# A change to a kernel

A Trainium2 kernel in Tile. Each change is traced through the code before it is run; then its result is given, and at the end why.

## The inputs

From the reference program:

~~~python
D_MODEL = 1024
BATCH = 1
SEQ = 128
DEPTH = 1
DEC_BATCH = 1
DEC_SEQ = 2048
PAST_LEN = 128
GRID_W = 64
D_MIX = D_MODEL
A_W = D_MIX // 4
B_W = D_MIX // 4
B_GROUPS = 4
B_HD = B_W // B_GROUPS
CHUNK = 128
C_W = D_MIX // 2
C_HEADS = 8
C_HD = C_W // C_HEADS
WIN_ROWS = 8
WIN_COLS = 16
Q_BLOCK = WIN_COLS
K_BLOCK = 2 * WIN_COLS
N_COL_BLOCKS = GRID_W // Q_BLOCK
CONV_K = 3
ALPHA = (2 * DEPTH) ** 0.25
BETA = (8 * DEPTH) ** -0.25
ATTN_SCALE = C_HD ** -0.5
NEG_INF = -1e30
_BRANCH_WIDTHS = (A_W, A_W, A_W, A_W, B_W, B_W, B_W, C_W, C_W, C_W, C_W)
IN_W = sum(_BRANCH_WIDTHS)
SPLIT_POINTS = tuple(sum(_BRANCH_WIDTHS[:i + 1]) for i in range(len(_BRANCH_WIDTHS) - 1))
kernel_name = "hybrid_dit_conv_gmlp_natten_step"
_first_inputs = setup_inputs
_narrow_inputs = setup_inputs
~~~

The reference program's inputs, by name, type and shape:

~~~text
x_prompt: float32 [1, 128, 1024]
x_sample: float32 [1, 2048, 1024]
cache_k: float32 [1, 1, 128, 8, 64]
cache_v: float32 [1, 1, 128, 8, 64]
c: float32 [1, 1024]
c_ctx: float32 [1024]
w_ada: float32 [1, 1024, 3072]
b_ada: float32 [1, 3072]
w_in: float32 [1, 1024, 3840]
conv_w: float32 [1, 3, 256]
gmlp_ln_g: float32 [1, 256]
gmlp_ln_b: float32 [1, 256]
w_spatial: float32 [1, 4, 128, 128]
b_spatial: float32 [1, 4, 128]
rpb: float32 [1, 8, 15, 31]
w_out: float32 [1, 1024, 1024]
ln_g: float32 [1, 1024]
ln_b: float32 [1, 1024]
~~~

## The kernel

This version passes the check below. Parts that the changes do not touch are left out, as marked.

~~~python
import heapq
from contextlib import ExitStack
import numpy as np
import concourse.bass as bass
import concourse.tile as tile
import concourse.bass_isa as bass_isa
from concourse import mybir
from concourse.masks import make_identity
from concourse._compat import with_exitstack
F32 = mybir.dt.float32
F32R = mybir.dt.float32r
F16 = mybir.dt.float16
# ... lines 13 to 16 left out
AX = mybir.AxisListType
PSUM = bass.MemoryType.PSUM
DRAM = bass.MemoryType.DRAM
P = 128
D = 1024
KB = 8
LAT = 2048
CTX = 128
TOK = LAT + CTX
NT = TOK // P
HEADS = 8
ALPHA = 2.0 ** 0.25
EPS = 1e-5
TILES = [(0, 512), (512, 512), (1024, 512), (1536, 512), (2048, 128)]
XA, BA, CA, GA, U0, V0, GB = 0, 256, 512, 768, 1024, 1280, 1536
# ... lines 32 to 37 stand in the diff
RSL = 767
RSP = 1008
RB_ROW0 = [0, 4, 12, 20]
RB_NROW = [11, 15, 15, 12]
COL0 = [0, 8, 24, 32]
UNITS = [(rb, j) for rb in range(4) for j in range(4)]
# ... lines 44 to 60 left out
def hybrid_step(ctx: ExitStack, tc: tile.TileContext, x_prompt, x_sample, cache_k, cache_v, c, c_ctx,
                w_ada, b_ada, w_in, conv_w, gln_g, gln_b, w_sp, b_sp, rpb, w_out, ln_g, ln_b, masks,
                y_prompt, y_sample, new_k, new_v):
    nc = tc.nc
    V, S, G, PE, SP = nc.vector, nc.scalar, nc.gpsimd, nc.tensor, nc.sync
    def open_pool(name, bufs=1, **kw):
        g = tc.tile_pool(name=name, bufs=bufs, **kw)
        return g, g.__enter__()
# ... lines 69 to 71 left out
    dram = ctx.enter_context(tc.tile_pool(name="scr", bufs=1, space=DRAM))
# ... lines 73 to 75 left out
    y_d = dram.tile([8, P, TOK], F32, name="y_d")
    g_d = dram.tile([4, D], F32, name="g_d")
    cons = ctx.enter_context(tc.tile_pool(name="cons", bufs=1, side="left"))
# ... lines 79 to 82 left out
    yst = ctx.enter_context(tc.tile_pool(name="yst", bufs=2, side="left"))
# ... lines 84 to 94 left out
        V.tensor_scalar(out=b, in0=bound, scalar1=floor, scalar2=None, op0=ALU.max)
        V.tensor_scalar(out=b.bitcast(I32), in0=b.bitcast(I32), scalar1=0x7F800000, scalar2=None,
                        op0=ALU.bitwise_and)
        V.tensor_scalar(out=inv, in0=b, scalar1=2.0 ** -14, scalar2=None, op0=ALU.mult)
        V.reciprocal(out=s, in_=inv)
# ... lines 100 to 113 left out
        V.tensor_scalar(out=t.bitcast(I32), in0=v.bitcast(I32), scalar1=1, scalar2=None,
                        op0=ALU.logical_shift_right)
        V.tensor_scalar(out=y.bitcast(I32), in0=t.bitcast(I32), scalar1=-1, scalar2=0x5F3759DF,
                        op0=ALU.mult, op1=ALU.add)
# ... lines 118 to 121 left out
    def w_dma(pool, c0, n, tag):
        st = pool.tile([P, KB, n], F32, name="wstage", tag=tag)
        SP.dma_start(out=st, in_=w_in[0, :, c0:c0 + n].rearrange("(k p) f -> p k f", p=P))
        return dict(st=st)
    def w_absmax(d, am):
        V.tensor_reduce(out=am, in_=d["st"], op=ALU.max, apply_absolute_value=True, axis=AX.XY)
# ... lines 128 to 136 left out
    def w_split(d, w, pool_engine):
        st, s = d.pop("st"), d["s"]
# ... lines 139 to 142 left out
        else:
            S.activation(out=w[:, 0], in_=st, func=AF.Copy, scale=s)
            V.scalar_tensor_tensor(out=w[:, 1], in0=st, scalar=s, in1=w[:, 0], op0=ALU.mult, op1=ALU.subtract)
# ... lines 146 to 149 left out
    xg, xp = open_pool("xphase", side="right")
    mg, modp = open_pool("modp", side="left")
    pg, bps = open_pool("bps", bufs=2, space=PSUM)
    def src_rows(i):
        return x_sample[0, i * P:(i + 1) * P, :] if i < NT - 1 else x_prompt[0]
    xn_t = {}
    def x_load(i):
        xt = xp.tile([P, D], F32, name="xt", bufs=8)
        SP.dma_start(out=xt, in_=src_rows(i))
        xn_t[i] = xt
    def x_stats(i, mv):
        st = xp.tile([P, 2, 6], F32, name="bst", bufs=2)
        for q in range(2):
            V.bn_stats(out=st[:, q, :], in_=xn_t[i][:, q * 512:(q + 1) * 512])
        V.bn_aggr(out=mv[:, 0:2], in_=st)
    def ln_chain(mv):
        V.tensor_scalar(out=mv[:, :, 1], in0=mv[:, :, 1], scalar1=EPS, scalar2=None, op0=ALU.add)
        rsqrt(mv[:, :, 1], mv[:, :, 2], mv[:, :, 3])
        V.scalar_tensor_tensor(out=mv[:, :, 3], in0=mv[:, :, 0], scalar=-1.0, in1=mv[:, :, 2], op0=ALU.mult, op1=ALU.mult)
    def x_seed(mv):
        v, y, t = mv[:, :, 1], mv[:, :, 2], mv[:, :, 3]
        V.tensor_scalar(out=v, in0=v, scalar1=EPS, scalar2=None, op0=ALU.add)
        V.tensor_scalar(out=t.bitcast(I32), in0=v.bitcast(I32), scalar1=1, scalar2=None, op0=ALU.logical_shift_right)
        V.tensor_scalar(out=y.bitcast(I32), in0=t.bitcast(I32), scalar1=-1, scalar2=0x5F3759DF, op0=ALU.mult, op1=ALU.add)
    def x_chain(mv):
        v, y, t = mv[:, :, 1], mv[:, :, 2], mv[:, :, 3]
        for _ in range(3):
            G.tensor_tensor(out=t, in0=y, in1=y, op=ALU.mult)
# ... lines 178 to 187 stand in the diff
    SP.dma_start(out=sc[:, :, 1], in_=c_ctx.rearrange("(k p) -> p k", p=P))
    bt = modp.tile([16, P], F32, name="bt")
    SP.dma_start(out=bt, in_=b_ada[0, 0:2 * D].rearrange("(b p) -> b p", p=P))
    S.activation(out=sct, in_=sc, func=AF.Tanh, scale=0.5)
    V.tensor_scalar(out=sct, in0=sct, scalar1=0.5, scalar2=0.5, op0=ALU.mult, op1=ALU.add)
    V.tensor_tensor(out=sc, in0=sc, in1=sct, op=ALU.mult)
    sc4 = cons.tile([P, KB, 4], F32R, name="sc4")
    S.activation(out=sc4[:, :, 0:2], in_=sc, func=AF.Copy)
    V.tensor_tensor(out=sc4[:, :, 2:4], in0=sc, in1=sc4[:, :, 0:2].bitcast(F32), op=ALU.subtract)
    wB = {}
    UG = {"u0": U0, "g0": GB, "u1": U0 + P, "g1": GB + P}
    was = {}
    def ada_dma(part, k):
        was[part, k] = modp.tile([P, D], F32, name="wa", bufs=WA_BUFS)
        SP.dma_start(out=was[part, k], in_=w_ada[0, k * P:(k + 1) * P, part * D:(part + 1) * D])
    for k in range(KB):
        ada_dma(0, k)
        if k == 0:
            x_load(NT - 1)
    wB["v"] = w_dma(brA, V0, 256, "z")
    x_load(0)
    for k in range(KB):
        ada_dma(1, k)
        if k == 5:
            wB["u0"] = w_dma(wr, UG["u0"], P, "wring")
        elif k == 6:
            wB["g0"] = w_dma(wr, UG["g0"], P, "wring")
    x_load(1)
    wB["u1"] = w_dma(wr, UG["u1"], P, "wring")
    wB["g1"] = w_dma(wst, UG["g1"], P, "wstage")
    wsp = tmpA.tile([P, 4, P], F32, name="wsp", tag="cvt", bufs=2)
    SP.dma_start(out=wsp, in_=w_sp[0].rearrange("g p q -> p g q"))
    gln = xp.tile([P, 256], F32, name="gln")
    bln = xp.tile([P, 256], F32, name="bln")
    SP.dma_start(out=gln, in_=gln_g[0:1, :].broadcast_to([P, 256]))
    SP.dma_start(out=bln, in_=gln_b[0:1, :].broadcast_to([P, 256]))
    bsb = xp.tile([P, 2, P], F32, name="bsb")
    for g in range(4):
        SP.dma_start(out=bsb[64 * (g % 2):64 * (g % 2) + 64, g // 2, :],
                     in_=b_sp[0, g:g + 1, :].broadcast_to([64, P]))
# ... lines 228 to 233 left out
    V.tensor_scalar(out=bT[:, 8:16], in0=bT[:, 8:16], scalar1=1.0, scalar2=None, op0=ALU.add)
    modT = cons.tile([P, 16, 2], F32, name="modT")
    mvp = cons.tile([P, 2, 4], F32, name="mvp")
# ... lines 237 to 244 left out
        V.tensor_tensor(out=modT[:, sl], in0=mT, in1=bT[:, sl].rearrange("p (b o) -> p b o", o=1).to_broadcast([P, 8, 2]), op=ALU.add)
    for part in range(2):
        ps = [bps.tile([P, 512], F32, name="m4ps", tag=t, bufs=b) for t, b in ((("pj", 3), ("pj", 3)), (("pj", 3), ("sps", 1)))[part]]
        for k in range(KB):
# ... lines 249 to 255 left out
            if (part, k) == (1, 1):
                mod_part(0)
                w_max(wB["v"])
                w_split(wB["v"], xp.tile([P, 2, KB, 256], F16, name="wB", bufs=4), False)
            if (part, k) == (1, 4):
                x_stats(0, mvp[:, 1])
                x_seed(mvp[:, 1:2])
                x_chain(mvp[:, 1:2])
                for h in range(2):
                    tp = bps.tile([P, 512], F32, name="tp", tag="tp")
                    for j in range(4):
                        PE.transpose(tp[:, j * P:(j + 1) * P], xn_t[NT - 1][:, (4 * h + j) * P:(4 * h + j + 1) * P], ident)
                    tp16.append(tp)
        m4s[part] = modp.tile([2, 2, 512], F32, name="m4", bufs=2)
        S.activation(out=m4s[part][:, 0], in_=ps[0][0:2, :], func=AF.Copy)
        V.tensor_copy(m4s[part][:, 1], ps[1][0:2, :])
    mod_part(1)
    mm = col(2)
    V.tensor_reduce(out=mm[:, 0:1], in_=modT[:, 0:8, :], op=ALU.max, apply_absolute_value=True, axis=AX.XY)
    V.tensor_reduce(out=mm[:, 1:2], in_=modT[:, 8:16, :], op=ALU.max, apply_absolute_value=True, axis=AX.XY)
    mm = all_max(mm, 2)
    b1, b2 = col(), col()
    V.scalar_tensor_tensor(out=b1, in0=mm[:, 1:2], scalar=32.0, in1=mm[:, 0:1], op0=ALU.mult, op1=ALU.add)
    s_h, inv_h = pow2(b1, 1e-20)
    V.tensor_scalar(out=modT, in0=modT, scalar1=s_h, scalar2=None, op0=ALU.mult)
    close_pool(mg)
    hg, hp_ = open_pool("hp", side="left")
    h_hi = hp_.tile([P, KB, TOK], F16, name="h_hi")
    h_lo = hp_.tile([P, KB, TOK], F16, name="h_lo")
    def transposed(t0, n, k0, g):
        tp = bps.tile([P, 512], F32, name="tp", tag="tp")
        for k in range(k0, k0 + g):
            for i in range(n // P):
                o = (k - k0) * n + i * P
                PE.transpose(tp[:, o:o + P], xn_t[t0 // P + i][:, k * P:(k + 1) * P], ident)
        return tp
    def make_h(t0, n, k0, g, tp=None):
# ... lines 293 to 298 stand in the diff
            a = slice((k - k0) * n, (k - k0 + 1) * n)
            S.activation(out=hf[:, a], in_=tp[:, a], func=AF.Identity, scale=modT[:, 8 + k, m:m + 1],
                         bias=modT[:, k, m:m + 1])
        hv = hf[:, 0:g * n].rearrange("p (g n) -> p g n", g=g)
        hi = h_hi[:, k0:k0 + g, t0:t0 + n]
        def to_hi():
            V.tensor_copy(hi, hv)
# ... lines 306 to 313 stand in the diff
    side = []
    acc = [0.0]
# ... lines 316 to 324 stand in the diff
            heapq.heappop(events)[2]()
        if not side:
            return
        acc[0] += ns
# ... lines 329 to 338 stand in the diff
    def proj(ps, w, mov, n):
        for k in range(KB):
            for i, (a, b) in enumerate(((0, h_hi), (0, h_lo), (1, h_hi))):
                PE.matmul(out=ps, lhsT=w[:, a, k, :], rhs=mov(b, k), start=(k == 0 and i == 0),
                          stop=(k == KB - 1 and i == 2))
# ... lines 344 to 346 left out
    def tokproj(ps, w, i):
        for k in range(KB):
            for q, (a, b) in enumerate(((h_hi, 0), (h_hi, 1), (h_lo, 0))):
                PE.matmul(out=ps, lhsT=a[:, k, i * P:(i + 1) * P], rhs=w[:, b, k, :],
                          start=(k == 0 and q == 0), stop=(k == KB - 1 and q == 2))
                tick(256 / 2.4)
    def gate(ps, wd, n, pool, nm):
        th = pool.tile([P, 512], F32, name=nm, tag=nm)
        S.activation(out=th[:, :n], in_=ps, func=AF.Tanh, scale=wd["ch"])
        V.scalar_tensor_tensor(out=th[:, :n], in0=th[:, :n], scalar=1.0, in1=ps, op0=ALU.add, op1=ALU.mult)
        return th
    wV = []
    def dma_wv(p):
        wV.append(w_dma(brA, VV0 + 256 * p, 256, "z"))
    def split_wv(p):
        w_split(wV[p], xp.tile([P, 2, KB, 256], F16, name="wV", tag="wB", bufs=4), False)
        w_scale(wV[p])
    jobs = []
    for hp in range(4):
        jobs += [("q", hp, Q0 + P * hp), ("k", hp, K0 + P * hp), ("gc", hp, GC + P * hp)]
        cb = hp // 2
        if hp % 2 == 0:
            jobs += [("xa", cb, XA + P * cb), ("ca", cb, CA + P * cb)]
        else:
            jobs += [("ba", cb, BA + P * cb), ("ga", cb, GA + P * cb)]
# ... lines 372 to 383 left out
        SP.dma_start(out=bass.AP(tensor=rs_d.tensor, offset=rs_d.offset + h * P * RSP,
                                 ap=[[16 * RSP + 32, 8], [RSP + 1, 16], [1, RSL]]),
                     in_=bass.AP(tensor=rp_d.tensor, offset=rp_d.offset + h * RP, ap=[[0, 8], [0, 16], [1, RSL]]))
    V.tensor_tensor(out=b2, in0=mm[:, 1:2], in1=mm[:, 0:1], op=ALU.add)
    V.tensor_scalar(out=b2, in0=b2, scalar1=1024.0, scalar2=None, op0=ALU.mult)
    BT = [(LAT, 128), (0, 128), (128, 128), (256, 256), (512, 256), (768, 256), (1024, 512), (1536, 512)]
    wug = {"u": xp.tile([P, 2, KB, 256], F16, name="wB", bufs=4), "g": xp.tile([P, 2, KB, 256], F16, name="wB", bufs=4)}
    uam = [col(2), col(2)]
    def ug_max(cb):
        w_max(wB["u%d" % cb], wB["g%d" % cb], am=uam[cb])
    def ug_split(cb):
        u, g = wB["u%d" % cb], wB["g%d" % cb]
        w_split(u, wug["u"][:, :, :, cb * P:cb * P + P], False)
        w_split(g, wug["g"][:, :, :, cb * P:cb * P + P], cb == 1)
# ... lines 398 to 400 left out
        g["cu"] = mul(g["ch"], u["c"])
    wspT = xp.tile([P, 4, P], F32, name="wspT")
    cv_sb = xp.tile([P, 512], F32, name="cv_sb")
    ckm = col(2)
    def prep_consts():
        wst_ps = bps.tile([P, 4, P], F32, name="wst_ps", tag="tp")
        for g in range(4):
            PE.transpose(wst_ps[:, g, :], wsp[:, g, :], ident)
        S.activation(out=wspT, in_=wst_ps, func=AF.Copy)
    def load_cache():
        SP.dma_start(out=conv_sb[:, 0, :], in_=conv_w[0, :, 0:P].rearrange("t p -> p t"))
        SP.dma_start(out=conv_sb[:, 1, :], in_=conv_w[0, :, P:2 * P].rearrange("t p -> p t"))
        SP.dma_start(out=cv_sb, in_=cache_v[0, 0].rearrange("t h d -> t (h d)"))
        ck_sb = tmpA.tile([P, 512], F32, name="ck_sb", tag="cvt", bufs=2)
        SP.dma_start(out=ck_sb, in_=cache_k[0, 0].rearrange("t h d -> t (h d)"))
        rp_sb = xp.tile([HEADS, RP], F32, name="rp_sb", tag="ug", bufs=2)
        G.memset(rp_sb, 0.0)
        SP.dma_start(out=rp_sb[:, 144:144 + 480].rearrange("h (r c) -> h r c", c=PITCH)[:, :, 0:31], in_=rpb[0])
        SP.dma_start(out=rp_d, in_=rp_sb)
        return ck_sb
# ... lines 421 to 440 stand in the diff
        make_h(LAT, P, 4 * j, 4, tp16[j])
    w_scale(wB["v"])
# ... lines 443 to 450 stand in the diff
        xs = [(BT[ti + 2][0] + i * P) // P for i in range(BT[ti + 2][1] // P)] if ti + 2 < len(BT) else []
        for i in {0: (7,), 1: (8,), 2: (9,), 3: (10, 11), 4: (12, 13), 5: (14, 15)}.get(ti, ()):
            x_load(i)
        if ti == 2:
            ck_sb = load_cache()
        est = 24 * nb * 107 + 96 * n / 2.4
        if ti == 3:
            post(0.3 * est, lambda: cache_max(ck_sb))
            dma_wv(0)
        if ti == 6:
            post(0.3 * est, lambda: w_max(wV[0]))
            post(0.5 * est, lambda: split_wv(0))
            post(0.7 * est, lambda: dma_wv(1))
        if ti == 7:
            job_dma(0)
            post(0.2 * est, lambda: w_max(wV[1]))
        if ti + 1 < len(BT):
            n0, nn = BT[ti + 1]
# ... lines 469 to 487 stand in the diff
            vps = bps.tile([P, 256], F32, name="vps", tag="vps")
            tokproj(vps, wB["v"]["w"], t0 // P + i)
            S.activation(out=vraw[:, i], in_=vps, func=AF.Copy, scale=wB["v"]["c"])
            if ti == 0:
                ug_max(1)
                ug_split(1)
                prep_consts()
            def v_stats(i=i, vraw=vraw, mv=mv):
# ... lines 496 to 510 stand in the diff
        ug = xp.tile([P, 2, 512], F32, name="ug", bufs=2)
# ... lines 512 to 525 stand in the diff
        if k < KB:
            gws[k] = xp.tile([P, D], F32, name="wa", tag="xt", bufs=8)
            SP.dma_start(out=gws[k], in_=w_ada[0, k * P:(k + 1) * P, 2 * D:3 * D])
    def gate_block(k):
        if k > 0:
            ws = gws.pop(k - 1)
            for g in range(2):
                for q in range(2):
                    PE.matmul(out=gps4[g], lhsT=sc4[:, k - 1, :], rhs=ws[q][:, g * 512:(g + 1) * 512],
                              start=(k == 1 and q == 0), stop=(k == KB and q == 1))
        if k < KB:
            wh = xp.tile([P, D], F32R, name="wah", tag="xt", bufs=8)
            wl = xp.tile([P, D], F32R, name="wal", tag="xt", bufs=8)
            S.activation(out=wh, in_=gws[k], func=AF.Copy)
            V.tensor_tensor(out=wl, in0=gws[k], in1=wh.bitcast(F32), op=ALU.subtract)
            gws[k] = wh, wl
        gate_dma(k + 2)
    def gate_end():
        gba = xp.tile([4, D], F32, name="gba", tag="xt", bufs=8)
        G.memset(gba, 0.0)
        SP.dma_start(out=gba[0:2], in_=b_ada[0:1, 2 * D:3 * D].broadcast_to([2, D]))
        for g in range(2):
            V.tensor_tensor(out=gba[:, g * 512:(g + 1) * 512], in0=gps4[g], in1=gba[:, g * 512:(g + 1) * 512], op=ALU.add)
        SP.dma_start(out=g_d, in_=gba)
    gate_dma(0)
    gate_dma(1)
    for k in range(KB + 1):
        side.append(lambda k=k: gate_block(k))
    side.append(gate_end)
    side.append(lambda: job_max(0))
    side.append(lambda: job_split(0))
    side.append(lambda: job_dma(1))
    for h in range(HEADS):
        side.append(lambda h=h: skew_bias(h))
    side.append(lambda: job_max(1))
    side.append(lambda: job_split(1))
    side.append(lambda: job_dma(2))
    acc[0] = 0.0
    period[0] = 3000.0
    cam = all_max(ckm, 2)
    v_ctx = cons.tile([P, 4, 256], F16, name="v_ctx")
    v_pr = cons.tile([P, 4, 256], F16, name="v_pr")
# ... lines 568 to 570 left out
        V.tensor_scalar(out=b, in0=am, scalar1=b2, scalar2=1.02, op0=ALU.mult, op1=ALU.mult)
        return b
    def prep_v(p):
        b = bound(wV[p]["am"])
        V.tensor_tensor(out=b, in0=b, in1=cam[:, 1:2], op=ALU.max)
        s_v, iv = pow2(b, 1.0)
        inv_v.append(iv)
        wV[p]["cv"] = mul(wV[p]["c"], s_v)
        hv = v_ctx[:, 2 * p:2 * p + 2, :]
        cvs = cv_sb[:, 256 * p:256 * p + 256].rearrange("t (a b) -> t a b", a=2)
        S.activation(out=hv[:, :, 0:P], in_=cvs, func=AF.Copy, scale=s_v)
        V.scalar_tensor_tensor(out=hv[:, :, P:256], in0=cvs, scalar=s_v, in1=hv[:, :, 0:P], op0=ALU.mult, op1=ALU.subtract)
    prep_v(0)
    prep_v(1)
# ... lines 585 to 592 stand in the diff
                vt = xp.tile([P, 2, 256], F16, name="vt", bufs=3)
            else:
                vt = v_pr[:, 2 * p:2 * p + 2, :]
            pv2 = vps.rearrange("t (a b) -> t a b", a=2)
            S.activation(out=vt[:, :, 0:P], in_=pv2, func=AF.Copy, scale=cv)
            V.scalar_tensor_tensor(out=vt[:, :, P:256], in0=pv2, scalar=cv, in1=vt[:, :, 0:P], op0=ALU.mult, op1=ALU.subtract)
            if i < NT - 1:
                SP.dma_start(out=v_d[i * P:(i + 1) * P, 2 * p:2 * p + 2, :], in_=vt)
            else:
                nv = xp.tile([P, 256], F32, name="nv", tag="hf", bufs=2)
                S.activation(out=nv, in_=vps, func=AF.Copy, scale=wV[p]["c"])
                SP.dma_start(out=new_v[0, 0, :, 4 * p:4 * p + 4, :].rearrange("t h d -> t (h d)"), in_=nv)
    flush()
    close_pool(pg)
    close_pool(xg)
    ag, ap = open_pool("attn", side="right")
    pg, aps = open_pool("aps", bufs=1, space=PSUM)
    QS = ap.tile([P, 2, TOK], F16, name="QS")
    KH = ap.tile([P, 2, TOK + CTX], F16, name="KH")
    KL = ap.tile([P, 2, TOK + CTX], F16, name="KL")
    VW = ap.tile([P, 8, 4, 256], F16, name="VW")
    sgc = ap.tile([P, TOK], F32, name="sgc")
    TB = ap.tile([P, 4, 608], F32, name="TB")
    PH = ap.tile([P, 3, 2 * 640], F16, name="PH")
    msk = ap.tile([P, MASK_N], BF16, name="msk")
    SP.dma_start(out=msk, in_=masks)
    G.memset(TB, 0.0)
    G.memset(PH, 0.0)
    z = brA.tile([P, 2180], F32, name="z", tag="z")
    G.memset(z, 0.0)
# ... lines 623 to 631 left out
    def gather_v(hp):
        for j in range(4):
            for r in range(4):
                src = bass.AP(tensor=v_d.tensor, offset=v_d.offset + (r * 64 + COL0[j]) * 1024 + hp * 256,
                              ap=[[1024, 32], [4 * 64 * 1024, 8], [1, 256]])
                SP.dma_start(out=VW[r * 32:(r + 1) * 32, :, j, :], in_=src)
    raws = {}
    def load_raw(hp):
        for h in range(2):
            r = ap.tile([P, RAWN], F32, name="raw%d" % h)
            SP.dma_start(out=r, in_=rs_d[2 * hp + h, :, 239:239 + RAWN])
            raws[h] = r
    st_ = {}
    def scale_raw(sig):
        for h in range(2):
            G.tensor_scalar(out=raws[h], in0=raws[h], scalar1=sig, scalar2=1.0, op0=ALU.mult, op1=ALU.mult)
    def tslot(u):
        rb, j = UNITS[u]
        return 2 * ((rb * 3 + (0, 1, 1, 2)[j]) % 2)
    def make_tables(u):
        if u >= 16:
            return
        rb, j = UNITS[u]
        if j == 2:
            return
        n = 32 * RB_NROW[rb]
        off = 144 + (0 if rb == 0 else -128) + (0, -8, -8, -16)[j]
        mo = MASK_OFF[(0, 1, 1, 2)[rb]] + n * (0, 1, 1, 2)[j]
        for h in range(2):
# ... lines 661 to 689 stand in the diff
                    rb, j = UNITS[u]
                    nr = RB_NROW[rb]
                    n = 32 * nr
                    q = QS[:, h, u * P:(u + 1) * P]
                    for i, kk in enumerate((KH, KL)):
                        PE.matmul(out=s[:, 0, 384:512], lhsT=q, rhs=kk[:, h, TOK:TOK + CTX], start=(i == 0), stop=(i == 1))
                    for i, kk in enumerate((KH, KL)):
                        win = kk[:, h, RB_ROW0[rb] * 64:(RB_ROW0[rb] + nr) * 64].rearrange("p (r c) -> p r c", c=64)
                        PE.matmul(out=s[:, 1, 0:n], lhsT=q, rhs=win[:, :, COL0[j]:COL0[j] + 32], start=(i == 0), stop=(i == 1))
                else:
                    n = 0
# ... lines 701 to 746 stand in the diff
                if ch == 0:
                    vt, kk = (v_ctx if u < 16 else v_pr)[:, hp, :], P
                else:
                    rb, j = UNITS[u]
                    vt, kk = VW[:, RB_ROW0[rb] // 4 + ch - 1, j, :], min(P, n - (ch - 1) * P)
                for i, (a, b) in enumerate(((0, 0), (0, 1), (1, 0))):
                    for h in range(2):
# ... lines 754 to 759 stand in the diff
                    self.ys = yst.tile([P, 8, 64], F32, name="yc", tag="yst")
                V.scalar_tensor_tensor(out=self.ys[:, :, j * 16:j * 16 + 16], in0=o.rearrange("p (r c) -> p r c", c=16),
                                       scalar=st_["cpv"], in1=sgc[:, u * P:(u + 1) * P].rearrange("p (r c) -> p r c", c=16),
                                       op0=ALU.mult, op1=ALU.mult)
                if j == 3:
                    SP.dma_start(out=y_d[4 + hp, :, rb * 512:(rb + 1) * 512], in_=self.ys.rearrange("p r c -> p (r c)"))
            else:
# ... lines 767 to 789 stand in the diff
        kind, idx, _ = jobs[cidx]
        wd = wj[cidx]
        w = wd["w"]
        if kind == "q":
            if idx == 0:
# ... lines 795 to 805 left out
        if kind == "ba":
# ... lines 807 to 810 left out
            def conv(ti):
                if ti >= len(TILES):
                    return
                t0, n = TILES[ti]
                zb = t0 + (0 if t0 < LAT else 1)
                ct = tmpA.tile([P, 512], F32, name="cvt", bufs=2)
                for q in range(3):
                    o = ct if q == 0 else tmpA.tile([P, 512], F32, name="c2")
                    G.tensor_scalar(out=o[:, :n], in0=z[:, zb + q:zb + q + n], scalar1=conv_sb[:, idx, q:q + 1], scalar2=1.0,
                                    op0=ALU.mult, op1=ALU.mult)
                    if q:
                        G.tensor_tensor(out=ct[:, :n], in0=ct[:, :n], in1=o[:, :n], op=ALU.add)
                cvts[ti] = ct
            conv(0)
        for ti, (t0, n) in enumerate(TILES):
# ... lines 826 to 856 left out
            elif kind == "k":
# ... lines 858 to 863 left out
                if ti == 0:
                    cps = aps.tile([P, P], F32, name="cps", tag="o")
                    PE.transpose(cps, ckt, ident)
                    for h in range(2):
                        a = slice(64 * h, 64 * h + 64)
                        S.activation(out=KH[a, h, TOK:], in_=cps[a], func=AF.Copy, scale=s_k[a])
                        V.scalar_tensor_tensor(out=KL[a, h, TOK:], in0=cps[a], scalar=s_k[a], in1=KH[a, h, TOK:],
                                               op0=ALU.mult, op1=ALU.subtract)
                if ti == 4:
                    rng = (2048, TOK + CTX)
                    kp = tmpA.tile([P, P], F32, name="kp", tag="th")
                    S.activation(out=kp, in_=ps, func=AF.Copy, scale=wd["c"])
                    def put_k(kp=kp, idx=idx):
                        kps = aps.tile([P, P], F32, name="kps", tag="o")
                        PE.transpose(kps, kp, ident)
                        kpt = tmpA.tile([P, P], F32, name="kpt", tag="c2")
                        S.activation(out=kpt, in_=kps, func=AF.Copy)
                        SP.dma_start(out=new_k[0, 0, :, 2 * idx:2 * idx + 2, :].rearrange("t h d -> t (h d)"), in_=kpt)
                    later.append(put_k)
# ... lines 883 to 887 left out
            elif kind == "gc":
                while later:
                    later.pop()()
                S.activation(out=sgc[:, t0:t0 + n], in_=ps, func=AF.Tanh, scale=wd["ch"])
                V.scalar_tensor_tensor(out=sgc[:, t0:t0 + n], in0=sgc[:, t0:t0 + n], scalar=1.0, in1=ps, op0=ALU.add, op1=ALU.mult)
            elif kind == "xa":
                S.activation(out=zr(t0, n), in_=ps, func=AF.Copy, scale=wd["c"])
            elif kind == "ca":
                V.scalar_tensor_tensor(out=zr(t0, n), in0=ps, scalar=wd["c"], in1=zr(t0, n), op0=ALU.mult, op1=ALU.mult)
            if ti == 0:
                job_max(cidx + 2)
            elif ti == 1:
                job_split(cidx + 2)
                job_dma(cidx + 3)
            if kind == "q" and ti == 3:
# ... lines 903 to 909 stand in the diff
        if kind == "k":
            sig = mul(s_q, s_k, const=8.0)
            st_["isig"] = mul(inv_q, inv_k, const=0.125)
            scale_raw(sig)
# ... lines 914 to 937 stand in the diff
    SP.dma_start(out=bet, in_=ln_b[0:1, :].broadcast_to([P, D]))
    gts = []
    for m in range(2):
        g_ = o2.tile([P, D], F32, name="gt%d" % m)
        SP.dma_start(out=g_, in_=g_d[m:m + 1, :].broadcast_to([P, D]))
        g2 = o2.tile([P, D], F32, name="g2", tag="r", bufs=3)
# ... lines 944 to 969 stand in the diff
        yh, xt = yhs.pop(i), xts.pop(i)
        ps = ops.tile([P, 2, 512], F32, name="ps")
        for f in range(2):
            for k in range(KB):
                for q, (a, b) in enumerate(((0, 0), (0, 1), (1, 0))):
                    PE.matmul(out=ps[:, f, :], lhsT=yh[:, a, k, :], rhs=wo[:, b, k, f * 512:(f + 1) * 512],
                              start=(k == 0 and q == 0), stop=(k == KB - 1 and q == 2))
        r = o2.tile([P, D], F32, name="r", bufs=3)
        st = o2.tile([P, 2, 6], F32, name="ost", bufs=2)
        gt = gts[0 if i < NT - 1 else 1]
        for f in range(2):
            a = slice(f * 512, (f + 1) * 512)
            V.tensor_tensor(out=r[:, a], in0=ps[:, f, :], in1=gt[:, a], op=ALU.mult)
            V.scalar_tensor_tensor(out=r[:, a], in0=xt[:, a], scalar=ALPHA, in1=r[:, a], op0=ALU.mult, op1=ALU.add)
            V.bn_stats(out=st[:, f, :], in_=r[:, a])
        mv = o2.tile([P, 6], F32, name="omv", bufs=2)
        V.bn_aggr(out=mv[:, 0:2], in_=st)
        V.tensor_scalar(out=mv[:, 1:2], in0=mv[:, 1:2], scalar1=EPS, scalar2=None, op0=ALU.add)
        rsqrt(mv[:, 1:2], mv[:, 2:3], mv[:, 3:4])
        V.tensor_scalar(out=mv[:, 4:5], in0=mv[:, 0:1], scalar1=mv[:, 2:3], scalar2=-1.0, op0=ALU.mult, op1=ALU.mult)
        S.activation(out=r, in_=r, func=AF.Identity, scale=mv[:, 2:3], bias=mv[:, 4:5])
        G.tensor_tensor(out=r, in0=r, in1=gam, op=ALU.mult)
        G.tensor_tensor(out=r, in0=r, in1=bet, op=ALU.add)
        dst = y_sample[0, i * P:(i + 1) * P, :] if i < NT - 1 else y_prompt[0]
        SP.dma_start(out=dst, in_=r)
    close_pool(pg)
    close_pool(og2)
    close_pool(og)
_INS = ['x_prompt', 'x_sample', 'cache_k', 'cache_v', 'c', 'c_ctx', 'w_ada', 'b_ada', 'w_in', 'conv_w',
        'gmlp_ln_g', 'gmlp_ln_b', 'w_spatial', 'b_spatial', 'rpb', 'w_out', 'ln_g', 'ln_b']
_OUTS = [((1, 128, 1024), 'float32'), ((1, 2048, 1024), 'float32'),
         ((1, 1, 128, 8, 64), 'float32'), ((1, 1, 128, 8, 64), 'float32')]
def kernel(**inputs):
# ... lines 1003 to 1011 left out
    for name, a in vals.items():
        arrays[f"in_{name}_dram"] = a
        args.append(nc.dram_tensor(f"in_{name}_dram", a.shape, _mybir.dt.from_np(a.dtype), kind="ExternalInput").ap())
    for i, (shape, dtype) in enumerate(_OUTS):
        dt = _mybir.dt.from_np(_np.dtype(dtype))
        args.append(nc.dram_tensor(f"out_{i}_dram", shape, dt, kind="ExternalOutput").ap())
# ... lines 1018 to 1021 left out
~~~

## The check

Each version is built for the chip and then run in the instruction-level simulator with its race detector on. The run must end, and the outputs must be finite and agree with the reference within bounds. A version can fail by a data race, a semaphore race, a deadlock, NaN or inf, wrong values, a read of memory that it has not written, or a refusal by the build. The simulator fills memory that was never written with NaN and refuses most reads of bytes that still belong to an earlier tile. Tile gives a tile its slot at its first write; tiles of one tag take their slots in the order in which the code first writes them, while other ready work may be reordered; a deadlock over slots is found when the kernel is built.

## Change 1, to the kernel above

~~~diff
--- before.py
+++ after.py
@@ -32,6 +32,8 @@
 Q0, K0, VV0, GC = 1792, 2304, 2816, 3328
 PJ = 3
 WA_BUFS = 14
+PACE = [6300.0, 6800.0, 6300.0, 4500.0]
+A_EXP, A_REC, A_VAL = 800.0, 2600.0, 6000.0
 PITCH = 32
 RP = 800
 RAWN = 528
@@ -178,10 +180,8 @@
             G.tensor_tensor(out=t, in0=t, in1=v, op=ALU.mult)
             G.tensor_scalar(out=t, in0=t, scalar1=-0.5, scalar2=1.5, op0=ALU.mult, op1=ALU.add)
             G.tensor_tensor(out=y, in0=y, in1=t, op=ALU.mult)
-        G.tensor_tensor(out=t, in0=mv[:, :, 0], in1=y, op=ALU.mult)
-        G.tensor_scalar(out=t, in0=t, scalar1=-1.0, scalar2=0.0, op0=ALU.mult, op1=ALU.add)
     def x_norm(i, mv):
-        S.activation(out=xn_t[i], in_=xn_t[i], func=AF.Identity, scale=mv[:, 2:3], bias=mv[:, 3:4])
+        V.tensor_scalar(out=xn_t[i], in0=xn_t[i], scalar1=mv[:, 0:1], scalar2=mv[:, 2:3], op0=ALU.subtract, op1=ALU.mult)
     sc = modp.tile([P, KB, 2], F32, name="sc")
     sct = modp.tile([P, KB, 2], F32, name="sct")
     SP.dma_start(out=sc[:, :, 0], in_=c[0].rearrange("(k p) -> p k", p=P))
@@ -293,6 +293,7 @@
         m = 0 if t0 < LAT else 1
         late = tp is None
         if late:
+            drain(("x", t0))
             tp = transposed(t0, n, k0, g)
         hf = xp.tile([P, 512], F32, name="hf", bufs=2)
         for k in range(k0, k0 + g):
@@ -306,8 +307,8 @@
         def to_lo():
             G.tensor_tensor(out=h_lo[:, k0:k0 + g, t0:t0 + n], in0=hv, in1=hi, op=ALU.subtract)
         if late:
-            post(1100.0, to_hi)
-            post(1600.0, to_lo)
+            post(1100.0, to_hi, ("h", t0))
+            post(1600.0, to_lo, ("h", t0))
         else:
             to_hi()
             to_lo()
@@ -316,9 +317,9 @@
     period = [1e9]
     events = []
     now = [0.0, 0]
-    def post(delay, fn):
+    def post(delay, fn, tag=None):
         now[1] += 1
-        heapq.heappush(events, (now[0] + delay, now[1], fn))
+        heapq.heappush(events, (now[0] + delay, now[1], fn, tag))
     def tick(ns):
         now[0] += ns
         while events and events[0][0] <= now[0]:
@@ -329,10 +330,20 @@
         while side and acc[0] >= period[0]:
             acc[0] -= period[0]
             side.pop(0)()
-    def drain():
-        while events:
-            now[0] = max(now[0], events[0][0])
-            heapq.heappop(events)[2]()
+    def drain(*tags):
+        base = now[0]
+        while True:
+            e = min((e for e in events if not tags or e[3] in tags), default=None)
+            if e is None:
+                break
+            events.remove(e)
+            heapq.heapify(events)
+            now[0] = max(now[0], e[0])
+            e[2]()
+        late, now[0] = now[0] - base, base
+        for i, e in enumerate(events):
+            events[i] = (max(base, e[0] - late), *e[1:])
+        heapq.heapify(events)
     def flush():
         while side:
             side.pop(0)()
@@ -421,20 +432,20 @@
     def cache_max(ck_sb):
         V.tensor_reduce(out=ckm[:, 0:1], in_=ck_sb, op=ALU.max, apply_absolute_value=True, axis=AX.X)
         V.tensor_reduce(out=ckm[:, 1:2], in_=cv_sb, op=ALU.max, apply_absolute_value=True, axis=AX.X)
-    def spatial(t0, n, vln, ug):
-        for cb in range(2):
-            sps = bps.tile([P, 512], F32, name="sps", tag="sps", bufs=1)
-            for i in range(n // P):
-                for g in range(2):
-                    PE.matmul(out=sps[64 * g:64 * g + 64, i * P:(i + 1) * P],
-                              lhsT=vln[i][:, cb * P + 64 * g:cb * P + 64 * g + 64],
-                              rhs=wspT[:, 2 * cb + g, :], start=True, stop=True)
-            yb = yst.tile([P, 512], F32, name="yb", tag="yst")
-            for i in range(n // P):
-                V.tensor_tensor(out=yb[:, i * P:(i + 1) * P], in0=sps[:, i * P:(i + 1) * P], in1=bsb[:, cb, :], op=ALU.add)
-            V.scalar_tensor_tensor(out=yb[:, :n], in0=yb[:, :n], scalar=wB["g%d" % cb]["cu"], in1=ug[:, cb, :n],
-                                   op0=ALU.mult, op1=ALU.mult)
-            SP.dma_start(out=y_d[2 + cb, :, t0:t0 + n], in_=yb[:, :n])
+    def spatial(cb, t0, n, vln, ug):
+        drain(("v", t0))
+        sps = bps.tile([P, 512], F32, name="sps", tag="sps", bufs=1)
+        for i in range(n // P):
+            for g in range(2):
+                PE.matmul(out=sps[64 * g:64 * g + 64, i * P:(i + 1) * P],
+                          lhsT=vln[i][:, cb * P + 64 * g:cb * P + 64 * g + 64],
+                          rhs=wspT[:, 2 * cb + g, :], start=True, stop=True)
+        yb = yst.tile([P, 512], F32, name="yb", tag="yst")
+        for i in range(n // P):
+            V.tensor_tensor(out=yb[:, i * P:(i + 1) * P], in0=sps[:, i * P:(i + 1) * P], in1=bsb[:, cb, :], op=ALU.add)
+        V.scalar_tensor_tensor(out=yb[:, :n], in0=yb[:, :n], scalar=wB["g%d" % cb]["cu"], in1=ug[:, cb, :n],
+                               op0=ALU.mult, op1=ALU.mult)
+        SP.dma_start(out=y_d[2 + cb, :, t0:t0 + n], in_=yb[:, :n])
     w_absmax(wB["u0"], uam[0][:, 0:1])
     w_absmax(wB["g0"], uam[0][:, 1:2])
     for j in range(2):
@@ -443,8 +454,8 @@
     w_absmax(wB["u1"], uam[1][:, 0:1])
     ug_max(0)
     w_absmax(wB["g1"], uam[1][:, 1:2])
+    x_norm(0, mvp[:, 1])
     ug_split(0)
-    x_norm(0, mvp[:, 1])
     pend = []
     for ti, (t0, n) in enumerate(BT):
         nb = n // P
@@ -469,19 +480,20 @@
             gk = 512 // nn
             m = KB // gk
             for j in range(m):
-                post(300.0 + (est - 4300.0) * j / (m - 0.5), lambda k=j * gk, n0=n0, nn=nn, gk=gk: make_h(n0, nn, k, gk))
+                post(300.0 + (est - 4300.0) * j / (m - 0.5), lambda k=j * gk, n0=n0, nn=nn, gk=gk: make_h(n0, nn, k, gk), ("h", n0))
         if xs:
+            tg = ("x", BT[ti + 2][0])
             mx = xp.tile([P, 4, 4], F32, name="mx", bufs=2)
             m = len(xs)
             dt = max(1400.0, 0.4 * est / m)
             t_ = 0.05 * est
             for j, i in enumerate(xs):
-                post(t_ + j * dt, lambda i=i, mx=mx, j=j: x_stats(i, mx[:, j]))
+                post(t_ + j * dt, lambda i=i, mx=mx, j=j: x_stats(i, mx[:, j]), tg)
             t_ += m * dt
-            post(t_, lambda mx=mx, m=m: x_seed(mx[:, 0:m]))
-            post(t_ + 700.0, lambda mx=mx, m=m: x_chain(mx[:, 0:m]))
+            post(t_, lambda mx=mx, m=m: x_seed(mx[:, 0:m]), tg)
+            post(t_ + 700.0, lambda mx=mx, m=m: x_chain(mx[:, 0:m]), tg)
             for j, i in enumerate(xs):
-                post(t_ + 4500.0 + j * max(1200.0, (0.5 * est - 4500.0) / m), lambda i=i, mx=mx, j=j: x_norm(i, mx[:, j]))
+                post(t_ + 4000.0 + j * max(900.0, (0.55 * est - 4500.0) / m), lambda i=i, mx=mx, j=j: x_norm(i, mx[:, j]), tg)
         mv = xp.tile([P, 4, 4], F32, name="mv", bufs=2)
         vraw = xp.tile([P, 4, 256], F32, name="vraw", bufs=2)
         for i in range(nb):
@@ -496,15 +508,15 @@
                 st = xp.tile([P, 6], F32, name="bst2", bufs=2)
                 V.bn_stats(out=st, in_=vraw[:, i])
                 V.bn_aggr(out=mv[:, i, 0:2], in_=st)
-            post(500.0, v_stats)
+            post(500.0, v_stats, ("v", t0))
         def v_norm(i, vraw=vraw, mv=mv):
             vl = vraw[:, i]
             G.tensor_scalar(out=vl, in0=vl, scalar1=mv[:, i, 2:3], scalar2=mv[:, i, 3:4], op0=ALU.mult, op1=ALU.add)
             G.tensor_tensor(out=vl, in0=vl, in1=gln, op=ALU.mult)
             G.tensor_tensor(out=vl, in0=vl, in1=bln, op=ALU.add)
-        post(600.0, lambda mv=mv, nb=nb: ln_chain(mv[:, 0:nb]))
+        post(600.0, lambda mv=mv, nb=nb: ln_chain(mv[:, 0:nb]), ("v", t0))
         for i in range(nb):
-            post(3300.0 + 2000.0 * i, lambda i=i, f=v_norm: f(i))
+            post(3300.0 + 2000.0 * i, lambda i=i, f=v_norm: f(i), ("v", t0))
         vln = [vraw[:, i] for i in range(nb)]
         if ti == 7:
             post(5000.0, lambda: split_wv(1))
@@ -512,14 +524,18 @@
         for cb in range(2):
             ups = bps.tile([P, 512], F32, name="ups", tag="pj", bufs=3)
             proj(ups[:, :n], wug["u"][:, :, :, cb * P:cb * P + P], nat(t0, n), n)
+            if cb == 1 and pend:
+                spatial(0, *pend[0])
             gps = bps.tile([P, 512], F32, name="gps", tag="pj", bufs=3)
             proj(gps[:, :n], wug["g"][:, :, :, cb * P:cb * P + P], nat(t0, n), n)
             th = gate(gps[:, :n], wB["g%d" % cb], n, tmpA, "th")
             V.tensor_tensor(out=ug[:, cb, :n], in0=ups[:, :n], in1=th[:, :n], op=ALU.mult)
         if pend:
-            spatial(*pend.pop())
+            spatial(1, *pend.pop())
         pend.append((t0, n, vln, ug))
-        drain()
+        if ti + 1 < len(BT):
+            drain(("h", BT[ti + 1][0]))
+    drain(None)
     gps4 = [bps.tile([4, 512], F32, name="gp%d" % g, tag="tp") for g in range(2)]
     gws = {}
     def gate_dma(k):
@@ -585,8 +601,8 @@
     for p in range(2):
         cv = wV[p]["cv"]
         for i in range(NT):
-            if p == 0 and i == 1:
-                spatial(*pend.pop())
+            if p == 0 and i in (1, 2):
+                spatial(i - 1, *pend[0])
             vps = bps.tile([P, 256], F32, name="vvps", tag="vps")
             tokproj(vps, wV[p]["w"], i)
             if i < NT - 1:
@@ -661,29 +677,17 @@
             G.tensor_tensor(out=TB[:, tslot(u) + h, P:P + n], in0=raws[h][:, off:off + n],
                             in1=msk[:, mo:mo + n], op=ALU.add)
     class Attn:
-        def __init__(self, hp):
+        def __init__(self, hp, pace):
             self.hp = hp
-            self.k = 0
-            self.p = {}
-            self.pt = {}
             self.ys = None
-            self.ph = 0
-        def left(self):
-            return self.k < 2 * 19
-        def step(self):
-            k, half = divmod(self.k, 2)
-            self.k += 1
-            if half == 0:
-                if k < 17:
-                    self.scores(k)
-                    make_tables(k + 1)
-            else:
-                if k >= 2:
-                    self.values(k - 2)
-                if k < 17:
-                    self.split(k)
-        def scores(self, u):
+            tg = ("a", hp)
+            for u in range(17):
+                if u:
+                    post((u - 0.8) * pace, lambda u=u: make_tables(u), tg)
+                post(u * pace, lambda u=u: self.scores(u, tg), tg)
+        def scores(self, u, tg):
             sp = []
+            sm = ap.tile([P, 4, 2], F32, name="sm", bufs=4)
             for h in range(2):
                 s = aps.tile([P, 2, 512], F32, name="s", tag="s", bufs=2)
                 if u < 16:
@@ -701,46 +705,46 @@
                     q = QS[:, h, LAT:TOK]
                     for i, kk in enumerate((KH, KL)):
                         PE.matmul(out=s[:, 0, 384:512], lhsT=q, rhs=kk[:, h, LAT:TOK], start=(i == 0), stop=(i == 1))
-                sp.append((s.rearrange("p a b -> p (a b)")[:, 384:512 + n], n))
-            out = []
+                sp.append(s.rearrange("p a b -> p (a b)")[:, 384:512 + n])
+            now[0] += 4 * (P + n) / 2.4
+            w = P + n
+            pts = []
             for h in range(2):
-                s, n = sp[h]
                 pt = ap.tile([P, 608], F32, name="pt", bufs=3)
-                sm = ap.tile([P, 4], F32, name="sm", bufs=8)
+                pts.append(pt)
                 if u < 16:
-                    V.tensor_tensor_reduce(out=pt[:, :P + n], in0=s, in1=TB[:, tslot(u) + h, 0:P + n], op0=ALU.add,
-                                           op1=ALU.max, scale=1.0, scalar=-3e38, accum_out=sm[:, 0:1])
-                    src = pt[:, :P + n]
+                    V.tensor_tensor_reduce(out=pt[:, :w], in0=sp[h], in1=TB[:, tslot(u) + h, 0:w], op0=ALU.add,
+                                           op1=ALU.max, scale=1.0, scalar=-3e38, accum_out=sm[:, 0, h:h + 1])
                 else:
-                    V.tensor_reduce(out=sm[:, 0:1], in_=s, op=ALU.max, axis=AX.X)
-                    src = s
-                V.tensor_scalar(out=sm[:, 1:2], in0=sm[:, 0:1], scalar1=st_["isig"], scalar2=-1.0, op0=ALU.mult, op1=ALU.mult)
-                S.activation(out=pt[:, :P + n], in_=src, func=AF.Exp, bias=sm[:, 1:2], scale=st_["isig"], accum_out=sm[:, 2:3])
-                out.append((pt, sm, n))
-            self.p[u] = out
-        def split(self, u):
-            pr = self.p.pop(u)
-            n = pr[0][2]
-            w = P + (n + P - 1) // P * P
-            for pt, sm, n in pr:
-                V.tensor_scalar(out=sm[:, 2:3], in0=sm[:, 2:3], scalar1=2.0 ** -14, scalar2=None, op0=ALU.mult)
-                V.reciprocal(out=sm[:, 3:4], in_=sm[:, 2:3])
-            for pt, sm, n in pr:
-                S.activation(out=pt[:, :P + n], in_=pt[:, :P + n], func=AF.Copy, scale=sm[:, 3:4])
+                    V.tensor_reduce(out=sm[:, 0, h:h + 1], in_=sp[h], op=ALU.max, axis=AX.X)
+            V.tensor_scalar(out=sm[:, 1], in0=sm[:, 0], scalar1=st_["isig"], scalar2=-1.0, op0=ALU.mult, op1=ALU.mult)
+            def expo(h):
+                S.activation(out=pts[h][:, :w], in_=pts[h][:, :w] if u < 16 else sp[h], func=AF.Exp, bias=sm[:, 1, h:h + 1],
+                             scale=st_["isig"], accum_out=sm[:, 2, h:h + 1])
+            post(A_EXP, lambda: expo(0), tg)
+            post(A_EXP + 600.0, lambda: expo(1), tg)
+            post(A_REC, lambda: self.split(u, pts, sm, w, tg), tg)
+        def split(self, u, pts, sm, w, tg):
+            V.tensor_scalar(out=sm[:, 2], in0=sm[:, 2], scalar1=2.0 ** -14, scalar2=None, op0=ALU.mult)
+            V.reciprocal(out=sm[:, 3], in_=sm[:, 2])
+            wp = (w + P - 1) // P * P
             ts = []
-            for pt, sm, n in pr:
-                b = self.ph % 3
-                self.ph += 1
-                hi = PH[:, b, 0:P + n]
-                lo = PH[:, b, w:w + P + n]
-                V.tensor_copy(hi, pt[:, :P + n])
-                G.tensor_tensor(out=lo, in0=pt[:, :P + n], in1=hi, op=ALU.subtract)
-                t = ap.tile([P, 10, P], F16, name="ptr", bufs=4)
-                SP.dma_start_transpose(out=t[:, 0:2 * w // P, :], in_=PH[:, b, 0:2 * w])
-                ts.append(t)
-            self.pt[u] = (ts, w // P, n)
-        def values(self, u):
-            t, nch, n = self.pt.pop(u)
+            def part(h):
+                pb = PH[:, (2 * u + h) % 3]
+                S.activation(out=pb[:, 0:w], in_=pts[h][:, :w], func=AF.Copy, scale=sm[:, 3, h:h + 1])
+                def low():
+                    V.scalar_tensor_tensor(out=pb[:, wp:wp + w], in0=pts[h][:, :w], scalar=sm[:, 3, h:h + 1],
+                                           in1=pb[:, 0:w], op0=ALU.mult, op1=ALU.subtract)
+                def turn():
+                    t = ap.tile([P, 10, P], F16, name="ptr", bufs=4)
+                    SP.dma_start_transpose(out=t[:, 0:2 * wp // P, :], in_=pb[:, 0:2 * wp])
+                    ts.append(t)
+                post(700.0, low, tg)
+                post(1200.0, turn, tg)
+            part(0)
+            post(700.0, lambda: part(1), tg)
+            post(A_VAL, lambda: self.values(u, ts, wp // P, w - P), tg)
+        def values(self, u, t, nch, n):
             hp = self.hp
             o = aps.tile([P, P], F32, name="o", tag="o")
             for ch in range(nch):
@@ -754,6 +758,7 @@
                         PE.matmul(out=o[64 * h:64 * h + 64, :], lhsT=vt[0:kk, a * P + 64 * h:a * P + 64 * h + 64],
                                   rhs=t[h][0:kk, b * nch + ch, :], start=(ch == 0 and i == 0),
                                   stop=(ch == nch - 1 and i == 2))
+            now[0] += nch * 3 * 80.0
             if u < 16:
                 rb, j = UNITS[u]
                 if j == 0:
@@ -767,23 +772,25 @@
                 ys = yst.tile([P, P], F32, name="yp", tag="yst")
                 V.scalar_tensor_tensor(out=ys, in0=o, scalar=st_["cpv"], in1=sgc[:, LAT:TOK], op0=ALU.mult, op1=ALU.mult)
                 SP.dma_start(out=y_d[4 + hp, :, LAT:TOK], in_=ys)
-    post = {}
+    outp = {}
     def open_out():
         close_pool(ag)
-        post["og"], post["op"] = open_pool("outp", side="right")
-        post["wo"] = post["op"].tile([P, 2, KB, D], F32R, name="wo")
-        wo_dma(0)
-        wo_dma(1)
+        outp["og"], outp["op"] = open_pool("outp", side="right")
+        outp["wo"] = outp["op"].tile([P, 2, KB, D], F32R, name="wo")
+        for k in range(4):
+            wo_dma(k)
+        for k in range(KB):
+            post(2500.0 + 1600.0 * k, lambda k=k: wo_split(k))
     def wo_dma(k):
         if k < KB:
-            post[k] = post["op"].tile([P, D], F32, name="wos", tag="wos", bufs=2)
-            SP.dma_start(out=post[k], in_=w_out[0, k * P:(k + 1) * P, :])
+            outp[k] = outp["op"].tile([P, D], F32, name="wos", tag="wos", bufs=4)
+            SP.dma_start(out=outp[k], in_=w_out[0, k * P:(k + 1) * P, :])
     def wo_split(k):
-        st = post.pop(k)
-        wo = post["wo"]
+        st = outp.pop(k)
+        wo = outp["wo"]
         S.activation(out=wo[:, 0, k, :], in_=st, func=AF.Copy)
         V.tensor_tensor(out=wo[:, 1, k, :], in0=st, in1=wo[:, 0, k, :].bitcast(F32), op=ALU.subtract)
-        wo_dma(k + 2)
+        wo_dma(k + 4)
     later = []
     cidx = 0
     while cidx < len(jobs):
@@ -903,7 +910,7 @@
                 ckt = tmpA.tile([P, P], F32, name="ckt", tag="c2")
                 SP.dma_start(out=ckt, in_=cache_k[0, 0, :, 2 * idx:2 * idx + 2, :].rearrange("t h d -> t (h d)"))
             if kind == "q" and ti == 1:
-                flush()
+                drain(("a", idx - 1))
                 if idx > 0:
                     load_raw(idx)
                     gather_v(idx)
@@ -914,24 +921,39 @@
             make_tables(0)
             wgc = wj[cidx + 1]
             st_["cpv"] = mul(mul(inv_v[idx // 2], wgc["c"]), const=2.0 ** -15)
-            at = Attn(idx)
-            side.extend([at.step] * 38)
-            acc[0] = -4000.0
+            Attn(idx, PACE[idx])
             if idx == 3:
-                side.append(open_out)
-                for k in range(KB):
-                    side.append(lambda k=k: wo_split(k))
-            period[0] = 1600.0 if idx < 3 else 1200.0
+                post(16 * PACE[3] + A_REC + A_VAL + 1000.0, lambda: (drain(("a", 3)), open_out()))
         cidx += 2 if kind == "ba" else 1
         if kind == "ba":
             job_split(cidx + 1)
             job_dma(cidx + 2)
-    flush()
+    drain()
     close_pool(pg)
     close_pool(hg)
-    op_, og, wo = post["op"], post["og"], post["wo"]
+    op_, og, wo = outp["op"], outp["og"], outp["wo"]
     og2, o2 = open_pool("outl", side="left")
     pg, ops = open_pool("ops", bufs=3, space=PSUM)
+    yhs, xts = {}, {}
+    def out_load(i):
+        if i >= NT:
+            return
+        yf = op_.tile([P, 8, P], F32, name="yf", tag="wos", bufs=4)
+        SP.dma_start(out=yf, in_=y_d[:, :, i * P:(i + 1) * P].rearrange("f p t -> p f t"))
+        xts[i] = o2.tile([P, D], F32, name="xr", bufs=3)
+        SP.dma_start(out=xts[i], in_=src_rows(i))
+        yhs[i] = yf
+    def out_split(i):
+        if i >= NT:
+            return
+        yf = yhs[i]
+        yh = o2.tile([P, 2, 8, P], F32R, name="yh", bufs=2)
+        S.activation(out=yh[:, 0], in_=yf, func=AF.Copy)
+        V.tensor_tensor(out=yh[:, 1], in0=yf, in1=yh[:, 0].bitcast(F32), op=ALU.subtract)
+        yhs[i] = yh
+    out_load(0)
+    out_split(0)
+    out_load(1)
     gam = o2.tile([P, D], F32, name="gam")
     bet = o2.tile([P, D], F32, name="bet")
     SP.dma_start(out=gam, in_=ln_g[0:1, :].broadcast_to([P, D]))
@@ -944,26 +966,6 @@
         SP.dma_start(out=g2, in_=g_d[2 + m:3 + m, :].broadcast_to([P, D]))
         G.tensor_tensor(out=g_, in0=g_, in1=g2, op=ALU.add)
         gts.append(g_)
-    yhs, xts = {}, {}
-    def out_load(i):
-        if i >= NT:
-            return
-        yf = op_.tile([P, 8, P], F32, name="yf", tag="wos", bufs=2)
-        SP.dma_start(out=yf, in_=y_d[:, :, i * P:(i + 1) * P].rearrange("f p t -> p f t"))
-        xts[i] = o2.tile([P, D], F32, name="xr", bufs=3)
-        SP.dma_start(out=xts[i], in_=src_rows(i))
-        yhs[i] = yf
-    def out_split(i):
-        if i >= NT:
-            return
-        yf = yhs[i]
-        yh = op_.tile([P, 2, 8, P], F32R, name="yh", bufs=2)
-        S.activation(out=yh[:, 0], in_=yf, func=AF.Copy)
-        V.tensor_tensor(out=yh[:, 1], in0=yf, in1=yh[:, 0].bitcast(F32), op=ALU.subtract)
-        yhs[i] = yh
-    out_load(0)
-    out_load(1)
-    out_split(0)
     for i in range(NT):
         out_split(i + 1)
         out_load(i + 2)
~~~

### Trace

1. Hunks in order.
 - Constants `PACE`, `A_EXP`, `A_REC`, `A_VAL`.
 - `x_chain` stops writing −mean·y to column 3. `x_norm` moves to VectorE as subtract, then mult.
 - `make_h` drains `("x", t0)`, and its `to_hi`/`to_lo` posts are tagged.
 - `post` takes a tag, and `drain` takes tags, restores `now[0]` and shifts what remains.
 - `spatial` is split per `cb` and drains `("v", t0)`. `x_norm(0, ...)` moves above `ug_split(0)`.
 - x, h and v events are tagged. The loop end drains only h, then `drain(None)`.
 - `Attn` is event driven: `sm` [P,4,2] bufs 4, `pt` bufs 3, `PH` slot `(2u+h)%3`, `ptr` bufs 4.
 - The dict `post` becomes `outp`; `wos` bufs go 2→4; `yh` moves to `o2`; the output helpers move up.

2. `x_norm`. It reads `mv[:, 0:1]` (mean, from `bn_aggr`) and `mv[:, 2:3]` (y after three Newton trips). `x_seed` overwrites only columns 1, 2 and 3, so the mean survives. (x − mean)·y equals the old y·x − mean·y. Both pointer scalars are F32; the Trainium skill requires two such scalars to share a dtype. Is column 3 still wanted elsewhere? `v_norm` reads it, but from `mv` after `ln_chain`, whose last line still writes it.

3. `drain`. Entries are `(time, seq, fn, tag)`; seq is unique, so `min` never compares functions. `drain(None)` has `tags=(None,)` and picks untagged events; `drain()` picks all. The shift `max(base, e[0] - late)` can collapse several events onto `base`, and seq then orders them. Does seq agree with data order? x: stats, seed, chain, norm are posted in that order. v: stats per i, `ln_chain`, norms, likewise. h: `to_hi` precedes `to_lo`. Untagged: `cache_max`, `w_max(wV[0])`, `split_wv(0)`, `dma_wv(1)`, then in ti 7 `w_max(wV[1])`, `split_wv(1)`: also in order. Mutation is in place with `heapify`, so a nested drain inside `tick` or `drain` leaves a valid heap.

4. Collapse could put three `make_h` calls ahead of the first `to_hi`, with `hf` bufs=2. Does that lock? The third `hf` write waits for the first tile's readers, `to_hi` on VectorE and `to_lo` on GpSimd. Neither reads anything the third call makes, so they stay ready work and the slot comes free.

5. x before h. At ti=0 `xs` is BT[2], tile 1, tag ("x",128). At ti=1 `make_h(128, ...)` drains that tag before `transposed`. At ti=5 the tag is ("x",1536), drained by ti=6's `make_h`. For BT[1], t0=0 has no events; its norm is `x_norm(0, mvp[:, 1])`, issued before the loop. At the end of each trip `drain(("h", BT[ti+1][0]))` runs every `make_h` and the `to_hi`/`to_lo` they post, so the next trip's `proj` reads written columns.

6. `spatial`. At ti=1, cb=1, `spatial(0, *pend[0])` drains ("v",2048), so all `v_norm` of ti=0 are issued before the matmuls read `vln`; `spatial(1, *pend.pop())` follows. `vraw`, `mv` and `ug` bufs=2 hold ti and ti+1 only. The slot of `ug` shared with `rp_sb` at ti=2: ug0 is finished in ti=1, and `rp_sb` ends with its own DMA, freeing a slot independently of ug1. After ti=7, `drain(None)` would leave any ("v",1536) event, but `if p == 0 and i in (1, 2)` calls `spatial`, which drains that tag before `close_pool(xg)`.

7. Untagged events across the weaker loop end. `w_max(wV[1])` in ti=7 needs `dma_wv(1)`, due at 0.7·30752 ≈ 21.5k of ti=6, whose ticks come to about 30.7k; seq also places it first. `cache_max` is posted in ti=3 and at the latest runs at `drain(None)`, ahead of `all_max(ckm, 2)`. The fifth `wB`-tag tile (wV[1]) is split 5000 after ti=7's `tokproj`, the last reader of `wB["v"]`.

8. `Attn` timing, pace 6300. scores(0) at 0 adds 4·(128+352)/2.4=800. expo at 1600 and 2200, split at 3400, part(0) then, `low` 4100, `turn` 4600; part(1) 4100, `turn` 5300; values 9400. `ts` thus gets h=0 then h=1 before `values`. `sm[:, 2]` is complete (both expos) before the reciprocal.

9. `PH` reuse. Slot (u,0) goes to (u+1,1): overwriting at T(u+1)+3300 against `turn` at T(u)+3800. The gap needed is T(u+1)−T(u) > 500; with pace 4500 and lag from one scores and one values (about 1000+1200) over 2000 remains. Slot (u,1) goes to (u+2,0), farther away. All touches are on one Tile tile, so its tracking orders the engines. Width: wp ≤ 640, 2·wp ≤ 1280, the row size. Columns w..wp hold zeros from `G.memset(PH, 0.0)` or older finite values, and `t[h][0:kk, ...]` leaves them out.

10. `pt` and `ptr`. `low` of h=1 is about 4000 after scores, before the next scores at 4500 or more; if lag reverses it, `low` still depends on nothing later. `ptr`: at pace 4500, u+1's turns come near u's values, so two units at most, four tiles. PSUM is unaltered: s 2×2 banks, o 1, pj 3. For u=16 the scores tile is held until expo, and only the next pair's scores want it, after the drain.

11. Does `values` read `sgc` before the `gc` job writes it? Attn starts at the end of k. gc tile 0 takes 24·512/2.4 = 5120 plus 800 of bumps, about 5.9k, against values(0) at 9.4k. At pace 4500 scores(1) adds another 800: 6.7k against 9.4k. The tick inside `proj` is left out; this count takes it as n/2.4, which agrees with the `est` formula.

12. `TB`: make_tables(u) at (u−0.8)·pace lies after scores(u−1). u=3 rewrites u=0's slot; u=4 (rb=1, index 3) uses slot b, last read by u=2. scores(u) comes after its table. The next `load_raw`, `gather_v` and scalars follow `drain(("a", idx - 1))`, where the old `flush()` stood. A preceding q write to `QS` would be in omitted lines, at an unchanged position.

13. End. The lambda posted for idx 3 runs `drain(("a", 3))` before `open_out()`; every nested post carries `tg`, so no use of `ap` follows `close_pool(ag)`. The final `drain()` also runs the `wo_split` posts. `post` is no longer rebound to a dict, and later printed uses say `outp`. Space: outp is 64+16=80 KiB against 88 before; `o2` gains 16 KiB to about 56, after `h_hi`/`h_lo` (68 KiB) are freed. `xr` bufs=3 covers i..i+2, `yh` bufs=2 covers i and i+1.

14. Weighing: no fault is left standing. The riskiest new access is the `PH` ring write in `part` against the earlier `turn`, closed by `post(u * pace, ...)` with pace ≥ 4500; next is `sgc`, closed by `A_VAL` after `A_REC`. The forecast is that the version passes, the residue being the omitted lines.

Verdict before the run: it passes the check (chance of passing: 85 in 100).

### Result

The version deadlocked.

~~~text
DeadlockException: Deadlock detected!
Tile pt_9931 (needed by I-9932, InstCustomDveAnt from kernel.py::716) is waiting for a slot of tag 'pt' (without tag= or offset=, a tile's tag is its name) of pool 'attn' (bufs=3); all of that tag's slots are held by pt_9860, pt_9862, pt_9929.
Tile s_9991 (needed by I-9992, InstMatmult from kernel.py::699) is waiting for a slot of tag 's' (without tag= or offset=, a tile's tag is its name) of pool 'aps' (bufs=2); all of that tag's slots are held by s_9924, s_9986.
If the tiles on a line above must be live at the same time, raise bufs= for their tag or give some of them another tag.
  line 1020, in kernel: with _tile.TileContext(nc) as tc:
~~~

## Trying a fix

Tag `pt` has three slots. `pt_9860`/`pt_9862` are both heads of one unit, `pt_9929`/`pt_9931` the next unit's; `s_9991`, two units on, only waits behind `s_9924`, which I-9932 must read. The last reader of a `pt` is `low`. At pace 4500 with w=608, `scores` adds 1013, `split` falls at 3613, `low` of head 0 at 4313. Each due event may run one tick of 213 late, and the next posts count from there: 4313+426 passes 4500. Then `scores(u+1)` is traced before both `low` calls, so its second `pt` write stands on VectorE ahead of the reader that frees a slot. `post(700.0, low, tg)` sets it off. A repair must put head 0's `low` ahead of the next scores. By the slot count a fourth buffer would do too, but its 2432 bytes per partition do not fit beside the other open pools.

~~~diff
--- before.py
+++ after.py
@@ -740,5 +740,5 @@
                     SP.dma_start_transpose(out=t[:, 0:2 * wp // P, :], in_=pb[:, 0:2 * wp])
                     ts.append(t)
-                post(700.0, low, tg)
+                low()
                 post(1200.0, turn, tg)
             part(0)
~~~

Head 0's `low` now comes with its `part`, by 3613+426 = 4039, at least 460 before the next scores at 4500; at paces 6300 and 6800 the room is larger even after a values bump of 1200. Head 1 may still follow those scores, which three slots allow. No memory is added, and `turn` still follows `low`. Left are omitted lines, an unprinted tick size, and a second fault in the final pools that this deadlock hid. Chance of passing: 77 in 100.

The patched version passed the check.

The run confirms that head 0's `low`, issued inside `part`, ends the deadlock; the patched version was not run on a chip. The patch cures it, giving up the 700 between ScalarE's copy and `low`. The margin is timed, not enforced, and 213 per tick is guessed from left-out lines. "A repair must put head 0's `low` ahead" is too strong: by the slot count an untested fourth `pt` buffer would serve too, if room were made for its 2432 bytes per partition.

## Why change 1 failed

The rule comes from the code and the message: two units want four `pt` slots and `bufs=3` gives three, so one tile of the older pair must be released before the next unit's second `pt` is written. Before the change `step` secured that: it ran `self.split(k)` before the next `self.scores(k)`. The message does not say why the scheduler did not bring the `low` calls forward.

On a chip. The build stops while the instructions are being ordered, so no program exists and nothing reaches a chip.

The trace in hindsight. Step 10 went wrong: "`low` of h=1 is about 4000 after scores, before the next scores at 4500 or more". The 4000 is 2600+700+700 and omits the bump inside `scores`. Step 8 had included it: its own part(1) at 4100 plus 700 gives 4800 for n=352, already past 4500, and n=480 gives 5013. Head 1 alone would leave a slot coming free, but head 0, at 4313 by the same sum, had only 187 to spare. Two late ticks, 426 by the guessed tick size, use that up, and step 10 did not work out head 0's time.

The fallback, "`low` still depends on nothing later", assumed that independent work would be scheduled around a blocked slot. That was never tested against `bufs=3` and two tiles per unit. Step 4 rests on the same assumption for `hf`; no message complains there, and the patched version keeps those lines.

Step 14's "no fault is left standing" inherits the slip: it ranks the `PH` ring and `sgc` as the riskiest accesses and leaves out `pt`. The order that the removed `step` had given to `split` and `scores` also went unexamined.

To carry over. When a fixed sequence is replaced by timed events, add up every delay, every clock bump and the lateness that ticks can add, from a tile's first write to its last reader, compare the sum with the smallest pace, and count the slots wanted if the next unit is issued first.
